# A change to a kernel

A Trainium2 kernel in raw Bass. Each change is traced through the code before it is run; then its result is given, and at the end why.

## The inputs

From the reference program:

~~~python
D_MODEL = 2048
BATCH = 1
SEQ = 256
DEPTH = 1
DEC_BATCH = 8
DEC_SEQ = 4
PAST_LEN = 2048
PAGE_SIZE = 128
D_MIX = D_MODEL
D_MLSTM = D_MIX // 2
N_HEADS = 4
HEAD_DIM = D_MLSTM // N_HEADS
D_CONV = D_MIX - D_MLSTM
CONV_WIDTH = 31
D_FF = 5632
CHUNK = 64
EPS = 1e-6
FFN_RES = 0.5
D_IN = 4 * D_MLSTM + 2 * D_CONV + 2 * N_HEADS
kernel_name = "hymba_mlstm_conformerconv_macaron_step"
_drawn_inputs = setup_inputs
def setup_inputs(seed: int = 0) -> dict:
    key = jax.random.key(seed)
    ks = iter(jax.random.split(key, 40))
    nrm = lambda shape, s: jax.random.normal(next(ks), shape, jnp.float32) * s
    gain = lambda shape: 1.0 + nrm(shape, 0.05)
    Lr = DEPTH
    b_f = jnp.broadcast_to(jnp.linspace(3.0, 6.0, N_HEADS, dtype=jnp.float32), (Lr, N_HEADS)) + nrm((Lr, N_HEADS), 0.01)
    return {
        "x_prompt": nrm((BATCH, SEQ, D_MODEL), 1.0),
        "x_sample": nrm((DEC_BATCH, DEC_SEQ, D_MODEL), 1.0),
        "state_mlstm_C": nrm((Lr, DEC_BATCH, N_HEADS, HEAD_DIM, HEAD_DIM), 0.1),
        "state_mlstm_n": nrm((Lr, DEC_BATCH, N_HEADS, HEAD_DIM), 0.1),
        "state_mlstm_m": nrm((Lr, DEC_BATCH, N_HEADS), 1.0),
        "state_conv": nrm((Lr, DEC_BATCH, CONV_WIDTH - 1, D_CONV), 0.5),
        "g_ffn1_pre": gain((Lr, D_MODEL)),
        "w_ffn1_gate": nrm((Lr, D_MODEL, D_FF), D_MODEL ** -0.5),
        "w_ffn1_up": nrm((Lr, D_MODEL, D_FF), D_MODEL ** -0.5),
        "w_ffn1_down": nrm((Lr, D_FF, D_MODEL), D_FF ** -0.5),
        "g_ffn1_post": gain((Lr, D_MODEL)),
        "g_mix_pre": gain((Lr, D_MODEL)),
        "w_in": nrm((Lr, D_MODEL, D_IN), D_MODEL ** -0.5),
        "b_igate": nrm((Lr, N_HEADS), 0.1),
        "b_fgate": b_f,
        "w_dw": nrm((Lr, CONV_WIDTH, D_CONV), CONV_WIDTH ** -0.5),
        "b_dw": nrm((Lr, D_CONV), 0.02),
        "g_conv_ln": gain((Lr, D_CONV)),
        "b_conv_ln": nrm((Lr, D_CONV), 0.02),
        "w_out": nrm((Lr, D_MIX, D_MODEL), D_MIX ** -0.5),
        "g_mix_post": gain((Lr, D_MODEL)),
        "g_ffn2_pre": gain((Lr, D_MODEL)),
        "w_ffn2_gate": nrm((Lr, D_MODEL, D_FF), D_MODEL ** -0.5),
        "w_ffn2_up": nrm((Lr, D_MODEL, D_FF), D_MODEL ** -0.5),
        "w_ffn2_down": nrm((Lr, D_FF, D_MODEL), D_FF ** -0.5),
        "g_ffn2_post": gain((Lr, D_MODEL)),
    }
def setup_inputs(seed=0):
    import zlib
    import numpy as np
    out = dict(_drawn_inputs(seed))
    spreads = {}
    factors = {'b_dw': 3.473, 'b_conv_ln': 7.614, 'g_ffn2_post': 3.455}
    for name, (base, spread) in spreads.items():
        noise = np.random.default_rng([zlib.crc32(name.encode()), seed]).standard_normal(out[name].shape)
        drawn = base * np.exp(spread * noise) if base else spread * noise
        out[name] = __import__('jax').numpy.asarray(drawn.astype(out[name].dtype))
    for name, factor in factors.items():
        out[name] = (out[name] * factor).astype(out[name].dtype)
    return out
~~~

## The kernel

This version passes the check below. Parts that the changes do not touch are left out, as marked.

~~~python
from contextlib import ExitStack
import concourse.bass as bass
import concourse.mybir as mybir
import numpy as np
F32 = mybir.dt.float32
F32R = mybir.dt.float32r
ALU = mybir.AluOpType
ACT = mybir.ActivationFunctionType
AX_X = mybir.AxisListType.X
P = 128
D_MODEL = 2048
D_FF = 5632
SEQ = 256
NB, NT = 8, 4
NS = NB * NT
TOK = SEQ + NS
H, DH = 4, 256
DC = DH // P
# ... lines 19 to 23 left out
XC = D_MODEL // P
CC = D_CONV // P
CH = 8
# ... lines 27 to 30 left out
HEAD_TILES = 12
LOOK = 3
SQ_BUFS = 2
# ... lines 34 to 39 left out
LAST_BANK = 5
# ... lines 41 to 44 left out
FFN_PIECES = sum(UP_PIECES) + sum(DOWN_PIECES)
FFN_TILES = sum(2 * n + XC for n in FF_HALVES)
EARLY_P, EARLY_T = FFN_PIECES, FFN_TILES
HEAD_P, HEAD_T = EARLY_P + XC // CH, EARLY_T + 1
OUT_P, OUT_T = EARLY_P + H * HEAD_TILES * XC // CH, EARLY_T + H * HEAD_TILES
FFN2_P, FFN2_T = OUT_P + XC * XC // CH, OUT_T + XC
PIECES = FFN2_P + FFN_PIECES
# ... lines 52 to 57 left out
R_BM, R_EM, R_GK, R_WI, ROWS = 0, TOK, 2 * TOK, 3 * TOK, 3 * TOK + NS
# ... lines 59 to 67 left out
EARLY = (0, "o0")
GATE_M = 32
TAP_PAIRS = (4, 3, 3, 4)
TAPS_FROM = (13, 10, 10, 10)
LATE = (3, 0, 0, 3)
# ... lines 73 to 93 left out
def dve_splits(g, i=None):
    if HEAD_P + MIX_FROM + LOOK <= g < HEAD_P + MIX + 8:
        return g - HEAD_P - LOOK in DVE_LO
    if i is None:
        for begin, n in ((0, 0), (EARLY_P, 4), (FFN2_P, 4)):
# ... lines 99 to 103 left out
class Chain:
    def __init__(self, eng, sem):
        self.eng, self.sem, self.base, self.k, self.i, self.per = eng, sem, 0, 0, None, 0
    def link(self, ins):
        ins.then_inc(self.sem, 1)
        self.k += 1
        self.eng.wait_ge(self.sem, at(self.base + self.k, self.per, self.i))
# ... lines 111 to 115 left out
def hybrid_layer_kernel(nc, stream, x_in, vecs, gate_w, gate_vec, c_in, n_in, conv_in,
                        y_out, cp_out, np_out, cs_out, ns_out, m_out, conv_out):
    with ExitStack() as ctx:
        def sb(name, shape, dt=F32):
            return ctx.enter_context(nc.sbuf_tensor(name, shape, dt))
        def sem(name):
            return ctx.enter_context(nc.semaphore(name))
# ... lines 123 to 138 left out
        sq = sb("sq", [P, 2, TOK])
# ... lines 140 to 216 left out
        ysum = rpost
        own = bass.AP(ident, 0, [[P, P], [Q_GROUP * NT, NB // Q_GROUP], [NS + NT, Q_GROUP], [1, NT]])
        qct = sq[:, :, :].rearrange("p a t -> p (a t)")[:, 0:DH]
        hm = sq
        kv4 = cpr[:, :, :].rearrange("p c e -> p (c e)").rearrange("p (a c m) -> p a c m", a=2, c=DC)
        psum = ctx.enter_context(nc.psum_tensor("bank", [P, 8, 512], F32))
        bank = [psum[:, i, :] for i in range(8)]
        landed = [sem(f"piece_landed{s}") for s in range(SLOTS)]
        x_landed = [sem(f"x_landed{n}") for n in range(len(X_GROUPS))]
        half_landed, half_hi, half_lo = sem("half_landed"), sem("half_hi"), sem("half_lo")
        gain_landed, first_landed, first_hi, first_lo = (sem("gain_landed"), sem("first_landed"), sem("first_hi"),
                                                         sem("first_lo"))
        vec_landed, small_landed = sem("vec_landed"), sem("small_landed")
        gates_landed, gates_scaled = sem("gates_landed"), sem("gates_scaled")
        sel_zero, sel_ready = sem("sel_zero"), sem("sel_ready")
        gates_part, gates_kept, gates_done = sem("gates_part"), sem("gates_kept"), sem("gates_done")
        hi_ready = sem("hi_ready")
        lo_ready = [sem(f"lo_ready{s}") for s in range(SLOTS)]
        piece_done = sem("piece_done")
# ... lines 236 to 242 stand in the diff
                                                       sem("rpost_ready"))
        y_scaled, y_new, y_pool, pool_t = sem("y_scaled"), sem("y_new"), sem("y_pool"), sem("pool_t")
        sig_ready, gated, h_f32, h_hi, h_ready = (sem("sig_ready"), sem("gated"), sem("h_f32"),
                                                  sem("h_hi"), sem("h_ready"))
        dve_chain, pool_chain = sem("dve_chain"), sem("pool_chain")
        pads_ready, gf_ready, az_ready, e_ready, ln_ready = (sem("pads_ready"), sem("gf_ready"), sem("az_ready"),
                                                             sem("e_ready"), sem("ln_ready"))
        args_ready, rows_ready, m_ready = sem("args_ready"), sem("rows_ready"), sem("m_ready")
        rows_stored, bc_landed = sem("rows_stored"), [sem(f"bc_landed{n}") for n in range(2)]
        colT_done, col_ready = sem("colT_done"), sem("col_ready")
        hist_landed, sigb_ready, u_ready = sem("hist_landed"), sem("sigb_ready"), sem("u_ready")
        tap_chain, red_ready, prod_ready = sem("tap_chain"), sem("red_ready"), sem("prod_ready")
        conv_done, ysum_added = sem("conv_done"), sem("ysum_added")
        w_exp, w_ready, wz_ready, mask_ready = sem("w_exp"), sem("w_ready"), sem("wz_ready"), sem("mask_ready")
        tr_done, dec_hi, dec_lo, vm_ready, tr_evicted = (sem("tr_done"), sem("dec_hi"), sem("dec_lo"),
                                                         sem("vm_ready"), sem("tr_evicted"))
        kv4_ready = sem("kv4_ready")
        qw_ready, den_ready = sem("qw_ready"), sem("den_ready")
        qc_done, qc_evicted, cu_done, cu_evicted = (sem("qc_done"), sem("qc_evicted"), sem("cu_done"),
# ... lines 262 to 310 left out
        def _(sp):
# ... lines 312 to 331 left out
            with sp.Fori(2, PIECES // SLOTS) as m:
# ... lines 333 to 335 left out
            for g in range(PIECES // SLOTS * SLOTS, PIECES):
# ... lines 337 to 362 left out
        def _(pe):
# ... lines 364 to 370 left out
            def multiply(T, g, j, k, mov_hi, mov_lo, first, last, kept=None):
# ... lines 372 to 374 left out
                pe.matmul(out, wh, mov_hi[:, k, :], start=first, stop=False)
                pe.matmul(out, wh, mov_lo[:, k, :], start=False, stop=False)
                return pe.matmul(out, wl, mov_hi[:, k, :], start=False, stop=last)
            def project(T, g, tper, gper, i, between=None):
                tile_start(T, tper, i)
                for n in range(XC // CH):
                    piece_start(g + n, gper, i)
                    for j in range(CH):
                        k = n * CH + j
                        last = multiply(T, g + n, j, k, xh, xl, k == 0, k == XC - 1)
                        if j == CH - 1:
                            last.then_inc(piece_done, 1)
                        if between is not None:
                            between(k)
            def project_first(T, g, x_from):
# ... lines 390 to 409 left out
                    pe.matmul(out[t], wh[t], xl[:, 0, :], start=False, stop=False)
                if x_from == 0:
                    piece_start(g, 0, None)
                for f in range(FIRST, FIRST * XC):
                    k, t = divmod(f, FIRST)
                    n, j = divmod(f, CH)
                    if x_from == 0 and n == 1:
                        if j == 0:
                            pe.wait_ge(half_lo, 1)
                        if j == CH // 2:
                            piece_start(g + n, 0, None)
                    elif j == 0:
                        piece_start(g + n, 0, None)
                    if t == 0:
                        pe.wait_ge(x_ready, x_from + k + 1)
                    last = multiply(T + t, g + n, j, k, xh, xl, k == 0, k == XC - 1)
                    if j == CH - 1:
                        last.then_inc(piece_done, 1)
            def keep_warm(n, out=bank[0]):
                for _ in range(n):
# ... lines 430 to 437 stand in the diff
                    mm.then_inc(norm_sum, 1)
            def post_norm(stage, banks):
# ... lines 440 to 446 stand in the diff
                    key_turns(0)
                pe.wait_ge(norm_fac, stage + 1)
                for b in banks:
                    for c, lo in enumerate(BLOCKS):
                        mm = pe.transpose(bank[b][:, lo:lo + P], nfac[:, c:c + 1].broadcast_to([P, P]), ident[:, :])
                    mm.then_inc(norm_row, 1)
            def down(T, g, tiles, n_chunks, tper, gper, i, h_from, half):
                for f in range(tiles * n_chunks):
                    t, k = divmod(f, n_chunks)
                    kept = t == tiles - 1 and i is None
                    if k == 0 and not kept:
                        tile_start(T + t, tper, i)
                    if f % CH == 0:
                        piece_start(g + f // CH, gper, i)
                        pe.wait_ge(h_ready, h_from + min(n_chunks, k + CH))
                    last = multiply(T + t, g + f // CH, f % CH, k, hh, hl, k == 0 and not (kept and half),
                                    k == n_chunks - 1 and not (kept and half == 0), LAST_BANK if kept else None)
                    if f % CH == CH - 1:
                        last.then_inc(piece_done, 1)
            def ffn(g, T, h_from, x_from, sums):
# ... lines 467 to 473 left out
                        project_first(T, g, x_from)
                        for q in range(FIRST, CH):
                            if q == CH - 1:
                                pe.wait_ge(rstd_ready, sums)
                            project(T + q, g + 2 * q, 0, 0, None, square_sum if q == FIRST else None)
                        start = 2
                    with pe.Fori(start, n // 2) as i:
                        for q in range(4):
                            project(T + q, g + 2 * q, 4, 8, i)
                    T, g = T + 2 * n, g + UP_PIECES[half]
                    tiles = 4 if half == 0 else 8
                    per = tiles * n // CH
                    with pe.Fori(0, XC // tiles - 1) as i:
                        down(T, g, tiles, n, tiles, per, i, h_from, half)
                    d = XC // tiles - 1
                    down(T + tiles * d, g + per * d, tiles, n, 0, 0, None, h_from, half)
                    T, g, h_from = T + XC, g + DOWN_PIECES[half], h_from + n
                return g, T
            pe.wait_ge(consts_ready, 1)
# ... lines 493 to 499 stand in the diff
                pe.wait_ge(x_first, 1)
                pe.wait_ge(x_second, 1)
                pe.wait_ge(x_ready, 2 * XC)
                for r in range(XC // Q_GROUP):
                    for j in range(Q_GROUP):
                        mm = pe.matmul(bank[7][GATE_M * j:GATE_M * (j + 1), 0:TOK], gwt[:, r * Q_GROUP + j, :],
                                       x[:, r * Q_GROUP + j, :], start=r == 0, stop=r == XC // Q_GROUP - 1,
                                       skip_group_check=True, tile_position=(0, GATE_M * j))
                mm.then_inc(gates_part, 1)
            def gate_sums():
                pe.wait_ge(sel_ready, 2)
                pe.wait_ge(gates_kept, 1)
                pe.matmul(bank[7][0:NS + H, 0:TOK], sel[:, :], scr[:, 4, :], start=True, stop=True).then_inc(gates_done, 1)
            def token_columns():
                pe.wait_ge(args_ready, 1)
                pe.wait_ge(rows_ready, 5)
                pe.wait_ge(tile_evicted, tile_of(0, "k1") + 1)
                I4 = ident[0:H, 0:H]
                for t in range(2):
# ... lines 519 to 527 left out
            def to_token_major(h):
# ... lines 529 to 532 left out
                for j, src in enumerate((2, 1)):
                    for c in range(DC):
                        mm = pe.transpose(bank[7][:, (2 * j + c) * P:(2 * j + c + 1) * P],
                                          kv4[:, src - 1, c, :], ident[:, :])
# ... lines 537 to 658 left out
            for p in range(MIX_FROM, MIX):
# ... lines 660 to 665 left out
                for j in range(CH):
                    k = p % 2 * CH + j
                    last = multiply(T, g, j, k, xh, xl, k == 0, k == XC - 1)
                    if j == CH - 1:
                        last.then_inc(piece_done, 1)
                    between(p, j)
            def multiply_conv(T, g, j, k, last):
# ... lines 673 to 677 left out
                return pe.matmul(out, wl, xh[:, k, :], start=False, stop=last)
            early = DC * (H - 1)
            for n in range(4 * early):
                q, k = divmod(n, early)
                p, j = divmod(n, CH)
                if k == 0:
                    tile_start(OUT_T + q, 0, None)
# ... lines 685 to 687 left out
                last = multiply(OUT_T + q, OUT_P + p, j, k, mh, ml, k == 0, False)
                if j == CH - 1:
                    last.then_inc(piece_done, 1)
                between(MIX + p, j)
            for n in range(4 * CC):
# ... lines 693 to 698 left out
                last = multiply_conv(OUT_T + q, OUT_P + 3 + p, j, k, False)
                if j == CH - 1:
                    last.then_inc(piece_done, 1)
                between(MIX + 3 + p, j)
            piece_start(OUT_P + 7, 0, None)
            pe.wait_ge(mix_ready, 2 * H)
            for q in range(4):
                for n in range(DC):
                    last = multiply(OUT_T + q, OUT_P + 7, DC * q + n, early + n, mh, ml, False, n == DC - 1)
                if q < 3:
                    last.then_inc(out0_done, 1)
            last.then_inc(piece_done, 1)
            def out_half(T, g, lo, i):
                piece_start(g, 8, i)
                for j in range(CH):
                    if lo:
                        last = multiply_conv(T, g, j, j, j == CH - 1)
                    else:
                        last = multiply(T, g, j, j, mh, ml, j == 0, False)
                last.then_inc(piece_done, 1)
            with pe.Fori(1, XC // 4) as i:
                for q in range(4):
                    tile_start(OUT_T + q, 4, i)
                    out_half(OUT_T + q, OUT_P + q, False, i)
# ... lines 723 to 729 stand in the diff
            prompt_memory(0)
            key_turns(2)
            prompt_memory(1)
            key_turns(3)
            prompt_memory(2)
            prompt_memory(3)
        @block.scalar
        def _(act):
            def split_hi(g, per=0, i=None):
                if g >= PIECES:
                    return
                act.wait_ge(landed[g % SLOTS], at(16 * (g // SLOTS + 1), 16 * per // SLOTS, i))
                if g >= SLOTS or i is not None:
                    act.wait_ge(piece_done, at(g - 3, per, i))
                act.activation(whi[:, g % SLOTS, :], raw[:, g % SLOTS, :], ACT.Copy).then_inc(hi_ready, 1)
            def load_table(k, func):
                act.activation(warm[:, k:k + 1], ones[:, 0:1], func)
            def pre_root(k):
                act.wait_ge(norm_sum, k + 1)
                act.activation(scr[:, 6, :], bank[4][:, 0:TOK], ACT.Sqrt, scale=1.0 / D_MODEL, bias=eps[:, 0:1])\
# ... lines 750 to 757 left out
            def x_operands(g, pre, stage, splits):
                n_new, n_x = (XC - 2) * stage, XC * (stage + 1)
                act.wait_ge(norm_row, 2 * stage + 2)
                act.activation(rpost[:, :], bank[5][:, 0:TOK], ACT.Copy).then_inc(rpost_ready, 1)
                for c in range(1, XC):
# ... lines 763 to 765 left out
                    if c == 1:
                        act.wait_ge(x_ready, n_x + 1)
                        act.activation(x[:, 0, :], bank[6][:, 0:TOK], ACT.Copy).then_inc(x_first, 1)
                        act.wait_ge(x_second, stage + 1)
# ... lines 770 to 773 left out
                    act.activation(y[:, c, :], x[:, c, :], ACT.Square).then_inc(xsq_ready, 1)
                    if c == 1:
                        act.wait_ge(x_first, stage + 1)
                        act.activation(y[:, 0, :], x[:, 0, :], ACT.Square).then_inc(xsq_ready, 1)
            def first_operands():
# ... lines 779 to 785 left out
                def square(c):
                    act.activation(y[:, c, :], x[:, c, :], ACT.Square).then_inc(xsq_ready, 1)
# ... lines 788 to 807 left out
            def ffn(g, T, f_from, sq_from, norm_at):
                for half, n in enumerate(FF_HALVES):
# ... lines 810 to 826 left out
                        gate_up(None, T, f_from, 0, (g + 15,), (g + 16,))
                        gate_up(None, T + 2, f_from + 1, 1, (), (g + 17,))
                        gate_up(None, T + 4, f_from + 2, 2, (), (g + 18,))
                        gate_up(None, T + 6, f_from + 3, 3, (), ())
                    with act.Fori(2 - 2 * half, n // 2) as i:
                        for jj in range(2):
                            g4 = g + 4 * jj
                            gate_up(i, T + 2 * jj, f_from + jj, i * 2 + jj, (g4 + 3, g4 + 4), (g4 + 5, g4 + 6))
                    T, g = T + 2 * n, g + UP_PIECES[half]
                    if half == 1 and norm_at == 4:
                        act.wait_ge(piece_done, g)
                        act.dma_start(late_kv[:, :, :, :], late.rearrange("h p t e -> p h t e")).then_inc(late_landed, 16)
                    tiles = 4 if half == 0 else 8
                    per = tiles * n // CH
                    loops = XC // tiles
                    if half == 0:
                        with act.Fori(0, loops) as i:
                            down_body(g, T, tiles, n, per, i, half, 0, 0, norm_at)
                    else:
                        for i in range(loops):
                            d = tiles * i
                            down_body(g + per * i, T + d, tiles, n, per, None, half, sq_from, d, norm_at + 1)
                    T, g, f_from = T + XC, g + DOWN_PIECES[half], f_from + n
            def down_body(g, T, tiles, n, per, i, half, sq_from, d0, norm_at):
                t = 0
                for p in range(per):
                    split_hi(g + p + LOOK, per, i)
                    if (p + 1) * CH >= (t + 1) * n:
                        if half == 1:
                            c = d0 + t
                            if c == XC - 3 and norm_at == 1:
                                early_operands("g_mix_pre", "g_ffn1_post")
                            if c == XC - 1:
                                load_table(norm_at, ACT.Sqrt)
                            if c < XC - 1:
                                act.wait_ge(tile_evicted, T + t + 1)
                                src = y[:, c, :]
                            else:
# ... lines 865 to 871 stand in the diff
                            elif c == XC - 1:
                                act.activation(y[:, c, :], src, ACT.Copy).then_inc(tile_evicted, 1)
                        t += 1
            first_operands()
            ffn(0, 0, 0, 0, 0)
            post_root(1, 4.0)
            x_operands(EARLY_P, "g_mix_pre", 0, NEXT_SPLITS)
            for p in range(10, 13):
                split_hi(EARLY_P + p)
            act.dma_start(upad[:, :, DEC_AT:UP_W], conv_in[0]).then_inc(hist_landed, 16)
            def gate_logs():
                act.wait_ge(gf_ready, 1)
                act.activation(g_az, g_f, ACT.Abs).then_inc(az_ready, 1)
                act.wait_ge(az_ready, 1)
                act.activation(g_e, g_az, ACT.Exp, scale=-1.0).then_inc(e_ready, 1)
                act.wait_ge(e_ready, 1)
                act.activation(log_f[:, 0:TOK], g_e, ACT.Ln, bias=ones[0:H, 0:1]).then_inc(ln_ready, 1)
            def gate_rows():
                act.wait_ge(args_ready, 1)
                for k in range(2):
# ... lines 892 to 917 left out
            def head_part(h, k):
# ... lines 919 to 941 left out
                if k == 8:
                    act.wait_ge(tile_evicted, tile_of(h, "v1") + 1)
                    for n in range(2):
                        last = act.activation(kv4[:, n, :, :].rearrange("p c (j t) -> p c j t", j=P // NS),
                                              four(qkvo[:, 1 + n, :, SEQ:TOK]), ACT.Copy)
                    last.then_inc(kv4_ready, 1)
# ... lines 948 to 982 left out
            def gate_part(h, o):
                if o in (2, 4):
# ... lines 985 to 988 left out
                    src = qkvo[:, 3, e, :] if (h, f"o{e}") == EARLY else scr[:, 3, :]
                    act.activation(qkvo[:, 3, e, :], src, ACT.Sigmoid).then_inc(osig_ready, 1)
# ... lines 991 to 994 left out
            def ln_part(p):
                if p == MIX - 6:
# ... lines 997 to 999 left out
                    act.activation(lnb[:, 0:4, :], yc[:, 0:4, :], ACT.Square).then_inc(ln_sq, 1)
                    act.wait_ge(ln_cent, 2)
                    act.activation(lnb[:, 4:7, :], yc[:, 4:7, :], ACT.Square).then_inc(ln_sq, 1)
                    act.activation(scr[:, 0, :], yc[:, 7, :], ACT.Square).then_inc(ln_sq, 1)
# ... lines 1004 to 1012 left out
                if p in (MIX + 1, MIX + 2):
                    n = p - MIX - 1
                    act.wait_ge(piece_done, OUT_P)
# ... lines 1016 to 1038 left out
            def out_squares(t, first, i):
                act.wait_ge(tile_evicted, at(OUT_T + t + 1, 4, i))
                act.wait_ge(ssq_added, at(SQ_BUFS + XC - 1 + t - 1, 4, i))
                if first:
                    act.wait_ge(mix_ready, 2 * H)
                act.activation(sq[:, t % 2, :], y[:, at(t, 4, i), :], ACT.Square).then_inc(sq_ready, 1)
            for t in range(4):
                out_squares(t, True, None)
            with act.Fori(1, XC // 4 - 1) as i:
                for p in range(8):
                    split_hi(OUT_P + p + LOOK, 8, i)
                    if p >= 4:
                        out_squares(p - 4, False, i)
            for p in range(8):
                split_hi(OUT_P + p + LOOK, 8, XC // 4 - 1)
                if p == 2:
                    early_operands("g_ffn2_pre", "g_mix_post")
                if 4 <= p < 7:
                    out_squares(p - 4, False, XC // 4 - 1)
            last = bank[(OUT_T + XC - 1) % 4][:, 0:TOK]
# ... lines 1059 to 1065 stand in the diff
            act.wait_ge(cs_stored, 16 * H)
            act.wait_ge(late_stored, 32 * H)
            ffn(FFN2_P, FFN2_T, sum(FF_HALVES), 2 * (XC - 1), 4)
            post_root(5, 4.0)
            def keep_turned(h):
                act.wait_ge(turned, h + 1)
                act.activation(late_kv[:, h, 2:4, :].rearrange("p t e -> p (t e)"), bank[6][:, :], ACT.Copy)\
                   .then_inc(late_turned, 1)
            def store_memory(h):
                act.wait_ge(late_done, h + 1)
                act.activation(late_c[:, h, :, :].rearrange("p c e -> p (c e)"), bank[(5, 7)[h % 2]][:, :], ACT.Copy)\
                   .then_inc(late_copied, 1)
                act.wait_ge(late_copied, h + 1)
                act.dma_start(cp_out[h], late_c[:, h, :, :]).then_inc(cp_stored, 16)
            keep_turned(0)
            act.wait_ge(norm_row, 6)
            act.activation(rpost[:, :], bank[5][:, 0:TOK], ACT.Copy).then_inc(rpost_ready, 1)
            keep_turned(1)
            store_memory(0)
            keep_turned(2)
            store_memory(1)
            keep_turned(3)
            store_memory(2)
            store_memory(3)
        @block.vector
        def _(dve):
            chain = Chain(dve, dve_chain)
            link = chain.link
            def split_lo(g, per=0, i=None):
                if g >= PIECES or not dve_splits(g, i):
                    return
                dve.wait_ge(hi_ready, at(g + 1, per, i))
                dve.tensor_tensor(wlo[:, g % SLOTS, :], raw[:, g % SLOTS, :], whi[:, g % SLOTS, :].bitcast(F32),
                                  ALU.subtract).then_inc(lo_ready[g % SLOTS], 1)
            def pre_factor(k):
                dve.wait_ge(norm_sd, k + 1)
                dve.reciprocal(rstd[:, :], scr[:, 6, :]).then_inc(rstd_ready, 1)
            def next_high(g):
# ... lines 1104 to 1109 stand in the diff
            def x_lo(pre, c, n_x):
                dve.wait_ge(x_hi, n_x + c + 1)
                dve.scalar_tensor_tensor(out=xl[:, c, :], in0=x[:, c, :], scalar=gain(pre, c),
                                         in1=xh[:, c, :].bitcast(F32), op0=ALU.mult, op1=ALU.subtract)\
                   .then_inc(x_ready, 1)
            def first_operands():
                def low(a, b, s=0):
                    return dve.tensor_tensor(wlo[:, s, a:b], raw[:, s, a:b], whi[:, s, a:b].bitcast(F32), ALU.subtract)
                dve.wait_ge(gain_landed, 16)
                dve.wait_ge(x_landed[0], 16)
                dve.tensor_scalar(xh[:, 0, :], x[:, 0, :], gain("g_ffn1_pre", 0), None, ALU.mult).then_inc(x_hi, 1)
                dve.wait_ge(first_hi, 1)
                low(0, FIRST * P).then_inc(first_lo, 1)
                x_lo("g_ffn1_pre", 0, 0)
                x_lo("g_ffn1_pre", 1, 0)
                dve.wait_ge(hi_ready, 1)
                low(FIRST * P, PIECE).then_inc(lo_ready[0], 1)
                dve.wait_ge(half_hi, 1)
                low(0, HALF, 1).then_inc(half_lo, 1)
                dve.wait_ge(hi_ready, 2)
# ... lines 1130 to 1138 left out
            def residual(g, stage, T, post, pre):
                n_x, n_t, n_new = XC * (stage + 1), XC * stage, (XC - 2) * stage
                dve.wait_ge(norm_row, 2 * stage + 1)
# ... lines 1142 to 1145 left out
                dve.wait_ge(old_first, stage + 1)
# ... lines 1147 to 1153 left out
                for m, c in enumerate(range(2, XC)):
# ... lines 1155 to 1158 left out
                    if m == 1:
                        dve.wait_ge(x_first, stage + 1)
# ... lines 1161 to 1173 left out
            def last_residual():
                dve.wait_ge(norm_row, 5)
                dve.wait_ge(y_scaled, LAST_GROUPS[-1][1])
                for n, (a, b) in enumerate(LAST_GROUPS):
# ... lines 1178 to 1181 left out
                    link(dve.tensor_tensor(t, y[:, a:b, :], row, ALU.mult))
                    dve.tensor_tensor(x[:, a:b, :], t, x[:, a:b, :], ALU.add).then_inc(y_new, 1)
            def square_tree(k):
                dve.wait_ge(xsq_ready, k)
                n = XC // 2
                while n:
                    ins = dve.tensor_tensor(y[:, 0:n, :], y[:, 0:n, :], y[:, n:2 * n, :], ALU.add)
                    if n > 1:
                        link(ins)
# ... lines 1191 to 1193 left out
            def evict_scaled(T, tper, i, out, k=None):
                src = bank[tile_bank(T)][:, 0:TOK]
                if k is None:
                    ins = dve.tensor_tensor(out, src, rstd[:, :], ALU.mult)
                else:
                    ins = dve.scalar_tensor_tensor(out=out, in0=src, scalar=k, in1=rstd[:, :], op0=ALU.mult,
# ... lines 1200 to 1202 left out
            def ffn(g, T, f_from, norm_at):
                for half, n in enumerate(FF_HALVES):
                    def gate_up(i, T, f, k, done, before, between):
                        for p in before:
                            split_lo(p, 8, i)
                        dve.wait_ge(piece_done, at(done[0], 8, i))
# ... lines 1209 to 1211 left out
                        dve.wait_ge(piece_done, at(done[1], 8, i))
# ... lines 1213 to 1239 left out
            def down_body(g, T, tiles, n, per, i, half, d0):
                t = 0
                for p in range(per):
                    split_lo(g + p + LOOK, per, i)
                    if (p + 1) * CH >= (t + 1) * n:
# ... lines 1245 to 1249 left out
                        dve.wait_ge(piece_done, at(g + p + 1, per, i))
                        out = y[:, at(d0 + t - 1, tiles, i), :]
                        src = bank[(T + t - 1) % 4][:, 0:TOK]
                        if half == 0:
                            ins = dve.tensor_copy(out, src)
                        else:
                            ins = dve.tensor_tensor(out, src, out, ALU.add)
                        ins.then_inc(tile_evicted, 1)
            def evict(p):
# ... lines 1259 to 1261 left out
                src = bank[tile_bank(T)][:, 0:TOK]
                dve.wait_ge(piece_done, HEAD_P + p)
                if kind[0] == "a":
                    if h:
                        dve.wait_ge(u_ready, 2 * h + j)
                    ins = dve.tensor_tensor(conv_a(h, j), src, rstd[:, :], ALU.mult)
                elif kind[0] == "b":
                    if h:
                        dve.wait_ge(sigb_ready, 2 * h + j)
                    ins = dve.tensor_tensor(conv_b(h, j), src, rstd[:, :], ALU.mult)
                elif kind[0] == "k":
                    ins = dve.scalar_tensor_tensor(out=qkvo[:, 1, j, :], in0=src, scalar=DH ** -0.5, in1=rstd[:, :],
                                                   op0=ALU.mult, op1=ALU.mult)
                elif kind[0] == "v":
                    ins = dve.tensor_tensor(qkvo[:, 2, j, :], src, rstd[:, :], ALU.mult)
                elif kind[0] == "q":
                    ins = dve.tensor_tensor(qkvo[:, 0, j, :], src, rstd[:, :], ALU.mult)
                else:
                    if 2 * h + j:
                        dve.wait_ge(osig_ready, 2 * h + j)
                    ins = dve.tensor_tensor(scr[:, 3, :], src, rstd[:, :], ALU.mult)
                ins.then_inc(tile_evicted, 1)
            first_operands()
# ... lines 1285 to 1290 stand in the diff
            m0 = gv[:, 2:2 + NB].rearrange("h (b t) -> h b t", t=1)
            dve.wait_ge(small_landed, 32)
            dve.wait_ge(pads_ready, 2)
            dve.tensor_copy(resets(igp), m0)
            dve.wait_ge(consts_ready, 1)
            dve.wait_ge(sel_zero, 1)
            for n in range(2):
                dve.tensor_reduce(sel[:, NS * n:NS * n + H],
                                  ident[:, :].rearrange("p (j m) -> p m j", m=GATE_M)[:, H * n:H * (n + 1), :], AX_X,
                                  ALU.add).then_inc(sel_ready, 1)
            dve.tensor_reduce(mask[:, :], mask4[:, :, :].rearrange("p j b -> p b j"), AX_X, ALU.add)\
               .then_inc(mask_ready, 1)
            pre_factor(2)
            dve.wait_ge(rstd_ready, 2)
            dve.wait_ge(piece_done, HEAD_P + MIX_FROM)
            gates = bank[7]
            rf, ri, lf, br = raw_f[:, 0:TOK], raw_i[:, 0:TOK], log_f[:, 0:TOK], b_run[:, :]
            bm_dec = bm_row[:, 0:NS].rearrange("h (b t) -> h b t", b=NB)
            dve.wait_ge(gates_done, 1)
            link(dve.tensor_tensor(rf, gates[NS:NS + H, 0:TOK], rstd[NS:NS + H, :], ALU.mult))
            dve.tensor_scalar(g_f, rf, gv[:, 1:2], None, ALU.add).then_inc(gf_ready, 1)
            link(dve.tensor_tensor(ri, gates[0:H, 0:TOK], rstd[0:H, :], ALU.mult))
# ... lines 1313 to 1319 left out
            for row in (lfm, lfb):
                for k in range(2):
                    last = dve.scalar_tensor_tensor(out=padded(row, k), in0=compact(g_f, k), scalar=0.0,
                                                    in1=compact(lf, k), op0=ALU.min, op1=ALU.subtract)
            link(last)
            dve.tensor_tensor_scan(br, one[:, :], lfb[:, :], 0.0, ALU.mult, ALU.add)
            link(dve.tensor_tensor_scan(mrun[:, :], lfm[:, :], igp[:, :], 0.0, ALU.add, ALU.max))
            for k in range(2):
                dve.tensor_tensor(compact(rows[:, R_BM:R_BM + TOK], k), padded(br, k), padded(mrun, k), ALU.subtract)
                last = dve.tensor_tensor(compact(rowc, k), padded(igp, k), padded(br, k), ALU.subtract)
            link(dve.tensor_tensor(bm_dec, padded(br, 1), padded(mrun, 1), ALU.subtract))
# ... lines 1331 to 1339 left out
            link(dve.tensor_reduce(turn[:, 1:2], cap[:, :], AX_X, ALU.max))
            dve.tensor_reduce(turn[:, 0:1], ntmp[:, 0, :], AX_X, ALU.add).then_inc(turn_ready, 1)
            dve.tensor_scalar(turn[:, 1:2], turn[:, 1:2], 0.0, None, ALU.is_ge).then_inc(turn_ready, 1)
            def tap(h, j, k):
# ... lines 1344 to 1350 left out
                else:
                    dve.wait_ge(tap_chain, n - 1)
                    ins = dve.scalar_tensor_tensor(out=out, in0=up_prompt(j, SEQ, k), scalar=w, in1=acc,
# ... lines 1354 to 1372 left out
            def conv_part(h, c):
# ... lines 1374 to 1380 left out
                first = TAP_PAIRS[h] * (c - TAPS_FROM[h])
                if 0 <= first < TAPS:
                    for k in range(first, min(first + TAP_PAIRS[h], TAPS)):
# ... lines 1384 to 1387 left out
            def head_part(h, k):
# ... lines 1389 to 1403 left out
                if k == 12:
# ... lines 1405 to 1410 left out
                    link(dve.tensor_tensor(bass.AP(qw, 0, [[DC * groups * NS, P], [groups * NS, DC], [NS + n, groups], [1, n]]),
                                           qkvo[:, 0, :, SEQ:TOK].rearrange("p c (r i) -> p c r i", r=groups),
                                           w.broadcast_to([P, DC, groups, n]), ALU.mult))
                    for r in range(groups):
                        old = n0[:, h, :, Q_GROUP * r:Q_GROUP * (r + 1)].unsqueeze(3).broadcast_to([P, DC, Q_GROUP, NT])
                        last = dve.tensor_tensor(qwn[:, :, n * r:n * (r + 1)].rearrange("p c (b t) -> p c b t", t=NT),
                                                 qw[:, :, r, n * r:n * (r + 1)].rearrange("p c (b t) -> p c b t", t=NT),
                                                 old, ALU.mult)
                    link(last)
                    dve.tensor_tensor(qwn[:, 0, :], qwn[:, 0, :], qwn[:, 1, :], ALU.add).then_inc(qw_ready, 1)
                if k == 13:
# ... lines 1422 to 1430 left out
                    link(dve.tensor_tensor(again, bank[7][:, SEQ:n + NS], wt[:, SEQ:n + NS], ALU.mult))
# ... lines 1432 to 1444 left out
                if k == 15:
                    dve.wait_ge(den_ready, h + 1)
                    link(dve.tensor_tensor(scr[:, 4, :], scr[:, 4, :], bc[:, h % 2, R_EM:R_EM + TOK], ALU.max))
                    dve.reciprocal(scr[:, 4, :], scr[:, 4, :]).then_inc(rden_ready, 1)
                first = k - 16 - LATE[h]
                for b in ((0, 1, 2), (3, 4), (5, 6, 7))[first] if 0 <= first < 3 else ():
                    dve.wait_ge(cu_done, NB * h + b + 1)
                    src = bank[4 if b % 2 else 7][:, :]
                    Cb = C[:, b, :, :].rearrange("p c e -> p (c e)")
                    g_st = bc[:, h % 2, R_WI + b * NT + NT - 1:R_WI + (b + 1) * NT]
                    dve.scalar_tensor_tensor(out=Cb, in0=Cb, scalar=g_st, in1=src, op0=ALU.mult,
# ... lines 1456 to 1458 left out
            def new_normaliser(h):
# ... lines 1460 to 1464 left out
                link(dve.tensor_reduce(nred[:, :, :].rearrange("p c b -> p (c b)"),
# ... lines 1466 to 1480 left out
            def ln_part(p):
# ... lines 1482 to 1489 left out
                if p == MIX - 5:
                    dve.wait_ge(ln_sq, 3)
                    dve.tensor_tensor(lnb[:, 0:3, :], lnb[:, 0:3, :], lnb[:, 4:7, :], ALU.add)
                    link(dve.tensor_tensor(lnb[:, 3, :], lnb[:, 3, :], scr[:, 0, :], ALU.add))
                    link(dve.tensor_tensor(lnb[:, 0:2, :], lnb[:, 0:2, :], lnb[:, 2:4, :], ALU.add))
# ... lines 1495 to 1499 left out
                if p == MIX - 2:
                    dve.wait_ge(ln_sd, 1)
                    link(dve.reciprocal(mean, scr[:, 2, :]))
# ... lines 1503 to 1526 left out
                    conv_part(h, p - CONV_AT[h])
                split_lo(HEAD_P + p + LOOK)
            def out_evict(t, i):
                dve.tensor_copy(y[:, at(t, 4, i), :], bank[(OUT_T + t) % 4][:, 0:TOK]).then_inc(tile_evicted, 1)
            for t in range(4):
                if t < 3:
                    dve.wait_ge(out0_done, t + 1)
                else:
                    dve.wait_ge(piece_done, OUT_P + 8)
                out_evict(t, None)
            dve.wait_ge(late_stored, 32 * H)
            with dve.Fori(1, XC // 4 - 1) as i:
                for p in range(8):
                    split_lo(OUT_P + p + LOOK, 8, i)
                    if p >= 4:
                        dve.wait_ge(piece_done, at(OUT_P + p + 1, 8, i))
                        out_evict(p - 4, i)
            for p in range(8):
                split_lo(OUT_P + p + LOOK, 8, XC // 4 - 1)
                if 4 <= p < 7:
# ... lines 1547 to 1557 stand in the diff
        def _(pool):
            def split_lo(g, per=0, i=None):
                if g >= PIECES or dve_splits(g, i):
                    return
                pool.wait_ge(hi_ready, at(g + 1, per, i))
                pool.tensor_tensor(wlo[:, g % SLOTS, :], raw[:, g % SLOTS, :], whi[:, g % SLOTS, :].bitcast(F32),
                                   ALU.subtract).then_inc(lo_ready[g % SLOTS], 1)
            def clear_ssq(k):
                if k:
                    pool.wait_ge(norm_sum, 2 * k)
                pool.memset(ssq[:, :], 0.0).then_inc(ssq_clear, 1)
                pool.wait_ge(ssq_clear, k + 1)
            def add_sq(stage, t, per=0, i=None):
                pool.wait_ge(sq_ready, at(XC * stage + t + 1, per, i))
                pool.tensor_tensor(ssq[:, :], ssq[:, :], sq[:, t % 2, :], ALU.add).then_inc(ssq_added, 1)
                pool.wait_ge(ssq_added, at(SQ_BUFS + (XC - 1) * stage + t + 1, per, i))
            def ffn(g, T, f_from, stage, k):
                for half, n in enumerate(FF_HALVES):
                    def gate_up(i, f, before, after):
                        if before is not None:
# ... lines 1578 to 1583 left out
                    if half == 0:
                        if stage == 0:
# ... lines 1586 to 1604 left out
                    if half == 0:
                        with pool.Fori(0, loops) as i:
                            down_body(g, tiles, n, per, i, half, stage, 0)
                    else:
                        for i in range(loops):
                            down_body(g + per * i, tiles, n, per, None, half, stage, tiles * i)
                    T, g, f_from = T + XC, g + DOWN_PIECES[half], f_from + n
            def down_body(g, tiles, n, per, i, half, stage, d0):
                t = 0
                for p in range(per):
                    split_lo(g + p + LOOK, per, i)
                    if (p + 1) * CH >= (t + 1) * n:
                        if half == 1 and d0 + t < XC - 1:
                            add_sq(stage, d0 + t)
                        t += 1
            pool.memset(ident[:, :], 0.0).then_inc(pool_chain, 1)
            pool.memset(ones[:, :], 1.0).then_inc(ssq_added, SQ_BUFS)
# ... lines 1622 to 1627 left out
            def second_chunk(stage):
                pool.wait_ge(rpost_ready, stage + 1)
                pool.wait_ge(y_second, stage + 1)
                pool.tensor_tensor(y[:, 1, :], y[:, 1, :], rpost[:, :], ALU.mult).then_inc(pool_t, 1)
                pool.wait_ge(pool_t, stage + 1)
                pool.tensor_tensor(x[:, 1, :], y[:, 1, :], x[:, 1, :], ALU.add).then_inc(x_second, 1)
            ffn(0, 0, 0, 0, 0)
            split_lo(EARLY_P + 3)
# ... lines 1636 to 1657 left out
            for n, (cm, step) in enumerate(((1, 0), (-1, 1))):
                for r in range(NB // Q_GROUP):
                    for lo, hi, at0 in ((0, 3, NS), (3, 4, 12 - (NS + NT) * 3)):
                        last = pool.affine_select(out=turns[:, r, lo:hi, :], in_=turns[:, r, lo:hi, :],
# ... lines 1662 to 1664 left out
                last.then_inc(cap_ready if n else pool_chain, 1)
# ... lines 1666 to 1668 left out
            split_lo(EARLY_P + 12)
# ... lines 1670 to 1686 left out
            def head_part(h, k):
                if k == 8:
# ... lines 1689 to 1698 left out
                    for c in range(DC):
                        last = pool.tensor_tensor(scr[:, 5 + c, :], qkvo[:, 1, c, :], bc[:, h % 2, R_GK:R_GK + TOK], ALU.mult)
                    last.then_inc(kg_ready, 1)
# ... lines 1702 to 1738 left out
            split_lo(FFN2_P + 3)
            second_chunk(1)
            ffn(FFN2_P, FFN2_T, sum(FF_HALVES), 2, 2)
# ... lines 1742 to 1753 left out
def _order(tiles, first):
    return [(t, k) for k in range(XC) for t in tiles[:first]] + [(t, k) for t in tiles[first:] for k in range(XC)]
# ... lines 1756 to 1767 left out
def kernel(**inputs):
# ... lines 1769 to 1789 left out
    assert len(stream) == PIECES
# ... lines 1791 to 1824 left out
~~~

## The check

Each version is built for the chip and then run in the instruction-level simulator with its race detector on. The run must end, and the outputs must be finite and agree with the reference within bounds. A version can fail by a data race, a semaphore race, a deadlock, NaN or inf, wrong values, a read of memory that it has not written, or a refusal by the build. The simulator fills memory that was never written with NaN and refuses most reads of bytes that still belong to an earlier tile.

## Change 1, to the kernel above

~~~diff
--- before.py
+++ after.py
@@ -236,7 +236,7 @@
         tile_evicted = sem("tile_evicted")
         consts_ready = sem("consts_ready")
         x_hi, x_ready, x_new = sem("x_hi"), sem("x_ready"), sem("x_new")
-        sq_ready, ssq_added, ssq_clear = sem("sq_ready"), sem("ssq_added"), sem("ssq_clear")
+        sq_ready, ssq_added, ssq_clear, sq_rest = sem("sq_ready"), sem("ssq_added"), sem("ssq_clear"), sem("sq_rest")
         xsq_ready, xsq_sum, t_ready = sem("xsq_ready"), sem("xsq_sum"), sem("t_ready")
         norm_sum, norm_sd = sem("norm_sum"), sem("norm_sd")
         norm_fac, norm_row, rstd_ready, rpost_ready = (sem("norm_fac"), sem("norm_row"), sem("rstd_ready"),
@@ -430,8 +430,10 @@
                     pe.matmul(out[:, 0:P], ones[:, :], ones[:, :], start=True, stop=True)
             def feature_sums():
                 pe.matmul(bank[4][:, 0:TOK], ones[:, :], y[:, 0, :], start=True, stop=True).then_inc(norm_sum, 1)
-            def token_sums(src, first, last):
+            def token_sums(src, first, last, rest=0):
                 for c, lo in enumerate(BLOCKS):
+                    if rest and c == 1:
+                        pe.wait_ge(sq_rest, rest)
                     mm = pe.matmul(bank[4][:, c:c + 1], src[:, lo:lo + P], ones[:, 0:1],
                                    start=first and c == 0, stop=last, skip_group_check=True)
                 if last:
@@ -440,7 +442,7 @@
                 pe.wait_ge(ssq_added, SQ_BUFS + (XC - 1) * (stage + 1))
                 token_sums(ssq, True, False)
                 pe.wait_ge(sq_ready, XC * (stage + 1))
-                token_sums(sq[:, 1, :], False, True)
+                token_sums(sq[:, 1, :], False, True, stage + 1)
                 if stage < 2:
                     keep_warm(2)
                 else:
@@ -493,7 +495,7 @@
             keep_warm(9)
             ffn(0, 0, 0, 0, 1)
             post_norm(0, (4, 5))
-            keep_warm(6)
+            keep_warm(5)
             project_first(EARLY_T, EARLY_P, XC)
             def gate_parts():
                 pe.wait_ge(gates_scaled, 1)
@@ -723,7 +725,7 @@
                 for q in range(4):
                     out_half(OUT_T + q, OUT_P + 4 + q, True, i)
             post_norm(1, (4, 5))
-            keep_warm(6)
+            keep_warm(5)
             ffn(FFN2_P, FFN2_T, sum(FF_HALVES), 2 * XC, 3)
             post_norm(2, (4, 5))
             key_turns(1)
@@ -865,7 +867,8 @@
                                 act.wait_ge(piece_done, g + per)
                                 src = bank[LAST_BANK][:, 0:TOK]
                             act.wait_ge(ssq_added, SQ_BUFS + sq_from + c - 1)
-                            act.activation(sq[:, c % 2, :], src, ACT.Square).then_inc(sq_ready, 1)
+                            n_sq = P if c == XC - 1 else TOK
+                            act.activation(sq[:, c % 2, 0:n_sq], src[:, 0:n_sq], ACT.Square).then_inc(sq_ready, 1)
                             if norm_at == 5:
                                 act.activation(y[:, c, :], src, ACT.Copy, scale=gain("g_ffn2_post", c))\
                                    .then_inc(y_scaled, 1)
@@ -1059,7 +1062,7 @@
             load_table(3, ACT.Sqrt)
             act.wait_ge(piece_done, FFN2_P)
             act.wait_ge(ssq_added, SQ_BUFS + XC - 1 + XC - 2)
-            act.activation(sq[:, 1, :], last, ACT.Square).then_inc(sq_ready, 1)
+            act.activation(sq[:, 1, 0:P], last[:, 0:P], ACT.Square).then_inc(sq_ready, 1)
             act.activation(y[:, XC - 1, :], last, ACT.Copy).then_inc(tile_evicted, 1)
             post_root(3, 1.0)
             x_operands(FFN2_P, "g_ffn2_pre", 1, NEXT_SPLITS)
@@ -1104,6 +1107,12 @@
                 dve.wait_ge(landed[g % SLOTS], 16 * (g // SLOTS + 1))
                 dve.wait_ge(piece_done, g - 3)
                 dve.tensor_copy(whi[:, g % SLOTS, :], raw[:, g % SLOTS, :]).then_inc(hi_ready, 1)
+            def rest_squares(stage, b, pieces):
+                dve.wait_ge(piece_done, pieces)
+                dve.wait_ge(ssq_added, SQ_BUFS + (XC - 1) * (stage + 1) - 1)
+                rest = sq[:, 1, P:TOK]
+                link(dve.tensor_copy(rest, bank[b][:, P:TOK]))
+                dve.tensor_tensor(rest, rest, rest, ALU.mult).then_inc(sq_rest, 1)
             def post_factor(k):
                 dve.wait_ge(norm_sd, k + 1)
                 dve.reciprocal(nfac[:, 0:3], nsd[:, 0:3]).then_inc(norm_fac, 1)
@@ -1285,6 +1294,7 @@
             square_tree(XC)
             ffn(0, 0, 0, 0)
             next_high(EARLY_P + 3)
+            rest_squares(0, LAST_BANK, EARLY_P)
             post_factor(1)
             residual(EARLY_P, 0, EARLY_T, "g_ffn1_post", "g_mix_pre")
             square_tree(2 * XC)
@@ -1547,11 +1557,13 @@
                     dve.wait_ge(piece_done, at(OUT_P + p + 1, 8, XC // 4 - 1))
                     out_evict(p - 4, XC // 4 - 1)
             next_high(FFN2_P + 3)
+            rest_squares(1, (OUT_T + XC - 1) % 4, FFN2_P)
             post_factor(3)
             residual(FFN2_P, 1, FFN2_T, "g_mix_post", "g_ffn2_pre")
             square_tree(3 * XC)
             dve.wait_ge(cs_stored, 16 * H)
             ffn(FFN2_P, FFN2_T, sum(FF_HALVES), 4)
+            rest_squares(2, LAST_BANK, PIECES)
             post_factor(5)
             last_residual()
         @block.gpsimd
~~~

### Trace

1. Hunks in order.
 - New semaphore `sq_rest`.
 - `token_sums` gains `rest`; on PE, before block `c == 1`, it waits `sq_rest`.
 - `post_norm` passes `stage + 1` for the `sq[:, 1, :]` sums into bank 4.
 - `keep_warm(6)` becomes `keep_warm(5)` twice (bank 0).
 - The ACT `down_body` square of chunk 15 shrinks to columns 0:128 of `sq[:, 1]`; its source is bank `LAST_BANK` = 5.
 - The ACT square after the output projection shrinks likewise; its source is `bank[(OUT_T + XC - 1) % 4]`.
 - New DVE helper `rest_squares` copies bank columns 128:288 to `sq[:, 1, 128:288]`, squares them in place and increments `sq_rest`.
 - Three calls of it, for stages 0, 1 and 2, each before `post_factor`.

2. Counts of `sq_rest`. Only `dve.tensor_tensor(rest, rest, rest, ALU.mult).then_inc(sq_rest, 1)` increments it, once per stage: 1, 2, 3. PE waits 1, 2, 3. One engine increments and nothing clears it, so no other increment can meet the wait. One more semaphore among the 256 is small growth.

3. Can DVE stall on its two waits? XC = 16.
 - `ssq_added` at stage 0: DVE waits 2 + 15 - 1 = 16. ACT waits `SQ_BUFS + sq_from + c - 1` = 2 + 0 + 15 - 1 = 16.
 - Stage 1: DVE 2 + 30 - 1 = 31; ACT `SQ_BUFS + XC - 1 + XC - 2` = 2 + 15 + 14 = 31.
 - Stage 2: DVE 2 + 45 - 1 = 46; ACT 2 + 30 + 14 = 46.
 - `piece_done`: DVE waits EARLY_P, FFN2_P and PIECES. For stages 0 and 2 ACT waits `g + per` at the last loop, the end of the same FFN; for stage 1 it names FFN2_P itself.
 These adds come from Pool's `add_sq(stage, d0 + t)` for chunks 0 to 14, fed by ACT, and need nothing DVE does after `rest_squares`. Before the call, `next_high` waits `g - 3`, which is EARLY_P or FFN2_P, already required. No cycle appears.

4. Are the `sq[:, 1, :]` bytes free? Chunk 13 was the slot's previous occupant. Pool's add of t = 13 is the 14th of the stage, and the waits 16, 31 and 46 are each 2 plus earlier stages plus 14. So that read is over before DVE writes. ACT writes columns 0:128 and DVE 128:288: disjoint. Earlier aliases (`hm`, `qct`) lie before the out squares, which wait `mix_ready`, and the stage 1 add count follows those squares.

5. Does PE read unwritten columns? `sq_ready` at 16(stage + 1) covers ACT's 0:128. Block 0 reads 0:128. The value of `BLOCKS` is left out; the transposes of width P at `lo` into 288 tokens suggest that the later blocks start at 128 or above, so they likely lie in DVE's part. The wait stands at c = 1, and c = 2 follows on the same queue. The values are squares of the same bank columns, so the sums are unchanged.

6. DVE neighbours. `link(dve.tensor_copy(...))` waits for the copy's own completion before the in-place multiply, which closes the same-engine read-after-write. The copy has one PSUM input and fp32 SBUF output; the multiply has two SBUF inputs, both starting at partition 0. All legal. `Chain` counts by itself; how the loops set `base` is partly left out, but `last_residual` links at the same place without a loop index.

7. Could the source bank be rewritten before DVE reads it? The PE token sums wait `sq_rest`, so everything later on PE, the `keep_warm` writes to bank 0 and the transposes into banks 4 and 5, is issued after DVE's copy. That closes the write-against-read side for all three stages. Dropping one warm matmul removes no increment.

8. Now two engines on one bank. At stage 0, ACT issues `act.activation(sq[:, c % 2, 0:n_sq], src[:, 0:n_sq], ACT.Square)` with `src = bank[LAST_BANK][:, 0:TOK]`, then a copy of all 288 columns of bank 5. DVE issues `dve.tensor_copy(rest, bank[b][:, P:TOK])` with b = 5. Is one ordered after the other? ACT's gates are `piece_done` at EARLY_P and `ssq_added` at 16; DVE's gates are exactly those two. Neither waits `sq_ready`, `tile_evicted` or `sq_rest` of the other. Both are released by the same increment and read bank 5 on all 128 partitions together.

9. Do disjoint columns help? The Square takes 0:128 and the DVE copy 128:288, but the Trainium skill's PSUM page says a bank within a partition is a separate RAM, and that a ScalarE read against a VectorE read on one bank and quadrant raises `PSUM_COLLISION` even at disjoint columns, with readers getting wrong data. ACT's following full copy overlaps even in columns. So nothing separates them in address or time.

10. How do the printed lines elsewhere treat this pair? `post_norm(0, (4, 5))` makes the same row in two banks; ACT takes bank 5 (`rpost`, on `norm_row` 2·stage + 2), and DVE starts on `norm_row` 2·stage + 1, though its source lines are left out. ACT's squares of chunks 0 to 14 read `y` after `tile_evicted`, not the bank DVE evicts. Before the change the last bank's printed consumers were on ACT alone. The new call breaks that separation at the first stage.

11. Stages 1 and 2 repeat it: stage 1 on `bank[(OUT_T + XC - 1) % 4]` with both engines gated by FFN2_P and 31; stage 2 on bank 5 with PIECES and 46, beside ACT's Square and the scaled copy to `y`.

12. Weighing. Semaphore counts, `sq` bytes, values and bank reuse all close. What remains is the unordered pair of reads of one PSUM bank by ACT and DVE, released by the same semaphores, met first at the end of the first FFN. Both operations being reads leaves doubt whether the detector reports it; the hardware rule counts it. The forecast is a PSUM bank conflict. If the detector ignores reads against reads, the version would pass, its riskiest access being PE's read of `sq[:, 1, P:TOK]`, closed by `pe.wait_ge(sq_rest, rest)`.

Verdict before the run: it fails with a data race (chance of passing: 42 in 100).

### Result

The version failed with a data race.

~~~text
PsumBankConflict: PSUM bank conflict (core 0): DVE READ(bank) and the earlier Activation READ(bank) both use PSUM bank 5, partitions 0-31, and nothing orders them: the earlier instruction is Activation instruction #412 and engine DVE is only synchronized with Activation instructions through #410.
Prior Instruction I-9352 : ACT Activation wait:S[ssq_added]>=16 out=[dt.float32@sq_set+288:[[576, 128], [1, 128]]] in=[dt.float32@bank_set+2560:[[4096, 128], [1, 128]], 0, 1, 0] func=ActivationFunctionType.Square  update:S[sq_ready]++1
Current Instruction I-11272 : DVE TensorCopy wait:S[ssq_added]>=16 out=[dt.float32@sq_set+416:[[576, 128], [1, 160]]] in=[dt.float32@bank_set+2688:[[4096, 128], [1, 160]]]  update:S[dve_chain]++1
~~~

## Trying a fix

Step 8 found it: ACT #412, the Square, and DVE's `tensor_copy` both wait `ssq_added` >= 16 and read bank 5. A repair can place DVE's read after ACT's last bank read, the following Copy, at all three stages; `sq_ready` alone would leave that Copy unordered.

~~~diff
--- before.py
+++ after.py
@@ -1108,7 +1108,8 @@
                 dve.wait_ge(piece_done, g - 3)
                 dve.tensor_copy(whi[:, g % SLOTS, :], raw[:, g % SLOTS, :]).then_inc(hi_ready, 1)
-            def rest_squares(stage, b, pieces):
+            def rest_squares(stage, b, pieces, evicted, count):
                 dve.wait_ge(piece_done, pieces)
                 dve.wait_ge(ssq_added, SQ_BUFS + (XC - 1) * (stage + 1) - 1)
+                dve.wait_ge(evicted, count)
                 rest = sq[:, 1, P:TOK]
                 link(dve.tensor_copy(rest, bank[b][:, P:TOK]))
@@ -1295,5 +1296,5 @@
             ffn(0, 0, 0, 0)
             next_high(EARLY_P + 3)
-            rest_squares(0, LAST_BANK, EARLY_P)
+            rest_squares(0, LAST_BANK, EARLY_P, tile_evicted, EARLY_T)
             post_factor(1)
             residual(EARLY_P, 0, EARLY_T, "g_ffn1_post", "g_mix_pre")
@@ -1558,5 +1559,5 @@
                     out_evict(p - 4, XC // 4 - 1)
             next_high(FFN2_P + 3)
-            rest_squares(1, (OUT_T + XC - 1) % 4, FFN2_P)
+            rest_squares(1, (OUT_T + XC - 1) % 4, FFN2_P, tile_evicted, FFN2_T)
             post_factor(3)
             residual(FFN2_P, 1, FFN2_T, "g_mix_post", "g_ffn2_pre")
@@ -1564,5 +1565,5 @@
             dve.wait_ge(cs_stored, 16 * H)
             ffn(FFN2_P, FFN2_T, sum(FF_HALVES), 4)
-            rest_squares(2, LAST_BANK, PIECES)
+            rest_squares(2, LAST_BANK, PIECES, y_scaled, XC)
             post_factor(5)
             last_residual()
~~~

ACT's Copy of chunk 15 brings `tile_evicted` to `EARLY_T` and `FFN2_T`, and its scaled copy brings `y_scaled` to 16. Both follow the Square on ACT's queue, so DVE reads the bank after both. The Copy needs nothing from `rest_squares`, so no cycle appears. The risk is the count: left-out eviction lines might give `tile_evicted` a different total, but ACT's and PE's waits use the same tile numbering. A pass is likely. Chance of passing: 88 in 100.

The patched version passed the check.

The run confirms that DVE's bank read, placed after ACT's Square and Copy, passes the check; the patched version was not run on a chip. The patch cures the fault. It gives up the overlap of the two engines' reads and keeps the split of the squares. The waits for stages 1 and 2 were not tested alone. The `tile_evicted` totals rest partly on left-out eviction lines, as the forecast admits.

## Why change 1 failed

The deciding rule is in the Trainium skill's page on PSUM: ScalarE and VectorE reads of one bank and quadrant collide even at disjoint columns. Before the change, these lines were safe, since ACT alone read the last chunk from its bank: one ACT Square took the whole chunk, and ACT's Copy followed. A chip could be harmed too: the page reports `PSUM_COLLISION` and wrong data for colliding reads. Not run on a chip.

The trace in hindsight. Step 8 decided it, by setting the two engines' gates side by side; step 9 supplied the bank rule. The result settles step 12's doubt: the detector does report a read against a read.

Step 3 is false in "for chunks 0 to 14". The waits 16, 31 and 46 are 2 plus earlier stages plus 14, so chunks 0 to 13 suffice. Its `add_sq(stage, d0 + t)` covers stages 0 and 2 only; Pool's adds for stage 1 are left out.

Step 5 inferred `BLOCKS`, and step 6 relied on `Chain` lines partly left out.

Step 11's repeats at stages 1 and 2 are not in the message. The printed gates bear them out, and the patched version orders the reads there too, with `tile_evicted` at `FFN2_T` and `y_scaled` at `XC`.

To carry over. When an access to PSUM moves to another engine, check that waits order it against the other engines' accesses to that bank and quadrant, even when both only read and their columns are disjoint. A shared release semaphore does not order them.
